# A change to a kernel

A Trainium2 kernel in raw Bass. Each change is traced through the code before it is run; then its result is given, and at the end why.

## The inputs

From the reference program:

~~~python
D_MODEL = 1024
BATCH = 1
SEQ = 512
DEPTH = 1
DEC_BATCH = 8
DEC_SEQ = 1
PAST_LEN = 4096
PAGE_SIZE = 128
MIX_WIDTH = D_MODEL
POOL_WIDTH = MIX_WIDTH // 2
POOL_GROUPS = 4
POOL_GROUP_DIM = POOL_WIDTH // POOL_GROUPS
POOL_WINDOWS = (2, 4, 8, 16)
POOL_BUF = max(POOL_WINDOWS) - 1
MLSTM_WIDTH = MIX_WIDTH - POOL_WIDTH
MLSTM_HEADS = 4
MLSTM_HEAD_DIM = MLSTM_WIDTH // MLSTM_HEADS
MLSTM_CHUNK = 64
N_MEM = 256
CA_HEADS = 4
CA_HEAD_DIM = D_MODEL // CA_HEADS
N_GROUPS = 4
EXPERTS_PER_GROUP = 4
N_EXPERTS = N_GROUPS * EXPERTS_PER_GROUP
TOP_K = 2
D_EXPERT = D_MODEL // 4
ALPHA = (2 * DEPTH) ** 0.25
BETA = (8 * DEPTH) ** -0.25
LN_EPS = 1e-5
GATE_OFF = POOL_WIDTH + 4 * MLSTM_WIDTH
IN_COLS = GATE_OFF + 2 * MLSTM_HEADS
kernel_name = "hymba_pool_mlstm_memxattn_hmoe_step"
F32 = jnp.float32
~~~

The reference program's inputs, by name, type and shape:

~~~text
x_prompt: float32 [1, 512, 1024]
x_sample: float32 [8, 1, 1024]
mem_prompt: float32 [1, 256, 1024]
cache_pool: float32 [1, 8, 15, 512]
state_mlstm_C: float32 [1, 8, 4, 128, 128]
state_mlstm_n: float32 [1, 8, 4, 128]
state_mlstm_m: float32 [1, 8, 4]
cache_mem_k: float32 [1, 8, 256, 4, 256]
cache_mem_v: float32 [1, 8, 256, 4, 256]
emb_ln_g: float32 [1024]
emb_ln_b: float32 [1024]
w_in: float32 [1, 1024, 2568]
b_i: float32 [1, 4]
b_f: float32 [1, 4]
pool_w: float32 [1, 4, 128, 128]
pool_scale: float32 [1, 512]
mlstm_norm_g: float32 [1, 512]
w_out: float32 [1, 1024, 1024]
ln1_g: float32 [1, 1024]
ln1_b: float32 [1, 1024]
ca_wq: float32 [1, 1024, 1024]
ca_wk: float32 [1, 1024, 1024]
ca_wv: float32 [1, 1024, 1024]
ca_wo: float32 [1, 1024, 1024]
ln2_g: float32 [1, 1024]
ln2_b: float32 [1, 1024]
w_gr: float32 [1, 1024, 4]
b_gr: float32 [1, 4]
w_er: float32 [1, 1024, 16]
b_er: float32 [1, 16]
w_gate: float32 [1, 16, 1024, 256]
w_up: float32 [1, 16, 1024, 256]
w_down: float32 [1, 16, 256, 1024]
ln3_g: float32 [1, 1024]
ln3_b: float32 [1, 1024]
~~~

## The kernel

This version passes the check below. Parts that the changes do not touch are left out, as marked.

~~~python
import numpy as np
import concourse.bass as bass
from concourse import mybir
from contextlib import ExitStack
F32 = mybir.dt.float32
BF16 = mybir.dt.bfloat16
U32 = mybir.dt.uint32
I32 = mybir.dt.int32
ALU = mybir.AluOpType
ACT = mybir.ActivationFunctionType
AX = mybir.AxisListType.X
D = 1024
NP_, NS = 512, 8
NTOK = NP_ + NS
TR = 128
NT = 5
SAMPLES = 3
# ... lines 18 to 21 left out
KC = D // 128
# ... lines 23 to 27 left out
NE, NG, EG = 16, 4, 4
DE = 256
C = 128
# ... lines 31 to 54 left out
LW = 3
# ... lines 56 to 59 left out
COLS = 396 + 128
# ... lines 61 to 63 left out
BIG = -3.0e38
NOROW = 4095
def rows_of(t):
    return NS if t == SAMPLES else TR
# ... lines 68 to 84 left out
        for n, lane, count, rank in PASS[p]:
# ... lines 86 to 96 left out
def layer_kernel(nc, a, o):
    (o_xp, o_xs, o_ppool, o_pC, o_pn, o_pm, o_pmk, o_pmv, o_spool, o_sC, o_sn, o_sm) = o
    ctx = ExitStack()
    with ctx:
        def sb(name, shape, dt=F32):
            return ctx.enter_context(nc.sbuf_tensor(name, shape, dt))
        def sem(name):
            return ctx.enter_context(nc.semaphore(name))
# ... lines 105 to 118 left out
        con = sb("con", [128, COLS])
# ... lines 120 to 125 left out
        smp = sb("smp", [128, 2560])
# ... lines 127 to 142 left out
        ps = [ctx.enter_context(nc.psum_tensor(f"ps{i}", [128, 512], F32)) for i in range(8)]
        RING_A, RING_D, MBANK = ps[0:3], ps[3:6], ps[6:8]
        ident = con[:, 0:128]
        invc = con[:, 256:320].rearrange("p (g c) -> p g c", g=4)
        def view(lo, n, pat=None, **kw):
# ... lines 148 to 167 left out
        memn = view(16878, 2048, "p (m d) -> p m d", m=2)
# ... lines 169 to 183 left out
        xturn = view(9376, NT * D, "p (t k q) -> p t k q", t=NT, k=KC)
        xg = view(6304, 3072, "p (s d) -> p s d", s=3)
        picks = view(6304, NT * C, "p (t c) -> p t c", t=NT)
        slots16 = con[:, 396:396 + C]
# ... lines 188 to 213 left out
        rt = smp[0:TR, 0:NT * 100].rearrange("p (t c) -> p t c", t=NT)
        lgT = smp[:, 512:512 + 2 * TR].rearrange("p (b c) -> p b c", b=2)
        Mb16 = sb("Mb16", [TR, NT, NE], BF16)
        dst = sb("dst", [TR, 2, NT], U32)
        tokg = smp[0:TR, 1024:1024 + 2 * LW * NT].rearrange("p (t k w) -> p t k w", t=NT, k=2)
        lists = smp[0:C, 1056:1056 + LW * NE].rearrange("p (e w) -> p e w", w=LW)
        list1 = smp[0:C, 1106:1106 + LW]
        flag = sb("flag", [1, 1], I32)
        turn = smp[0:1, 1001:1005]
        part3 = smp[:, 0:2 * NT].rearrange("p (t q) -> p t q", t=NT)
        mean3, square3 = smp[:, 16:16 + NT], smp[:, 24:24 + NT]
        sortc = smp[:, 2304:2304 + SORTC]
        lists2 = smp[:, 2400:2400 + LW * KCOL].rearrange("p (n w) -> p n w", w=LW)
        idx2 = smp[:, 2446:2446 + KCOL].bitcast(U32)
        chosen = smp[0:1, 2462:2462 + NSORT].bitcast(I32)
        eps = sb("eps", [128, 1])
        act_full, act_free, dve_full, dve_free = sem("act_full"), sem("act_free"), sem("dve_full"), sem("dve_free")
# ... lines 231 to 237 stand in the diff
        x3_centred, x3_scaled, last_ready, x_out, half_out = [sem(s) for s in ("x3_centred", "x3_scaled", "last_ready", "x_out", "half_out")]
        var_ready, rstd_ready = sem("var_ready"), sem("rstd_ready")
        out_done, beta_out = sem("out_done"), sem("beta_out")
        mk_out, mv_out, mask_out = sem("mk_out"), sem("mv_out"), sem("mask_out")
# ... lines 242 to 260 left out
        rt_act, rt_dve = sem("rt_act"), sem("rt_dve")
        mask_ready, dst_ready, lst_zero, lst_out, idx_in = [sem(s) for s in ("mask_ready", "dst_ready", "lst_zero", "lst_out", "idx_in")]
# ... lines 263 to 271 left out
        sortc_in, chosen_ready, idx2_ready, pick_known = [sem(s) for s in ("sortc_in", "chosen_ready", "idx2_ready", "pick_known")]
# ... lines 273 to 276 left out
        x3_in = [sem(f"x3_in{t}") for t in range(NT)]
# ... lines 278 to 314 left out
        def _(pe):
            na, nd = [0], [0]
            def bank_a():
                k = na[0]
                na[0] += 1
                if k >= 3:
                    pe.wait_ge(act_free, k - 2)
                return RING_A[k % 3]
            def bank_d():
                k = nd[0]
                nd[0] += 1
                if k >= 3:
                    pe.wait_ge(dve_free, k - 2)
                return RING_D[k % 3]
            mm = nc.tensor.matmul
# ... lines 330 to 333 left out
            def contract(out, lhs, rhs, n=KC):
                for k in range(n):
                    last = mm(out, lhs(k), rhs(k), start=(k == 0), stop=(k == n - 1))
                return last
            def project(name, cts, src=xT, groups=GRP):
                w = use_block(name)
                for ct in cts:
                    for c0, cn in groups:
                        bk = bank_a()
                        last = contract(bk[:, 0:cn], lambda k: w[:, k, ct * 128:ct * 128 + 128],
# ... lines 344 to 361 stand in the diff
                        else:
                            use_block(name)
                    last = mm(bk[:, :], memT[:, k, m * 128:m * 128 + 128], w[:, k, :], start=(k == 0), stop=(k == KC - 1))
                last.then_inc(act_full, 1)
                used[BI[name]] = (act_full, na[0])
                at["memory", name, m] = na[0]
            def transpose_cache():
                pe.wait_ge(cache_in, 16)
                bk = bank_d()
                n = NS * NPOOL
                for g in range(4):
                    last = nc.tensor.transpose(bk[:, g * n:g * n + n], cache[:, g * 128:g * 128 + 128], ident[0:n, 0:n])
                last.then_inc(dve_full, 1)
            def transpose_keys(m):
                pe.wait_ge(act_free, at["memory", "wk1", m])
                for q in range(2):
                    bk = bank_a()
                    for k in range(4):
                        last = nc.tensor.transpose(bk[:, k * 128:k * 128 + 128], mkn[:, m, (4 * q + k) * 128:(4 * q + k + 1) * 128], ident)
                    last.then_inc(act_full, 1)
            def transpose_x(t, ready, nth=None):
                pe.wait_ge(ready, t + 1 if nth is None else nth + 1)
                n = rows_of(t)
                for q in range(2):
                    bk = bank_a()
                    for k in range(4):
# ... lines 388 to 397 stand in the diff
            transpose_keys(0)
            memory_block("wv0", 1)
            transpose_keys(1)
            transpose_x(0, x0_ready)
            memory_block("wv1", 0)
            for t in (1, 2, 3):
                transpose_x(t, x0_ready)
            memory_block("wv1", 1)
            transpose_cache()
# ... lines 407 to 412 stand in the diff
                    for g in range(4):
                        k = 2 * g + j
                        last = mm(bk[32 * g:32 * g + 32, 0:cn], wg[:, 8 * k:8 * k + 32], xT[:, k, c0:c0 + cn], start=(j == 0), stop=(j == 1))
                last.then_inc(act_full, 1)
            gate_parts = na[0]
            project("q", range(1))
            pe.wait_ge(act_free, gate_parts)
            for c0, cn in GRP:
                bk = bank_a()
                mm(bk[0:36, 0:cn], con[:, 340:376], parts[:, c0:c0 + cn], start=True, stop=True).then_inc(act_full, 1)
            project("q", range(1, 4))
            project("k", range(4))
            qk_groups = na[0]
            w = use_block("v")
            for t in range(NQT):
                bk = bank_d()
                contract(bk[:, :], lambda k: xT[:, k, t * TR:t * TR + TR], lambda k: w[:, k, :]).then_inc(dve_full, 1)
            bk = bank_d()
            for k in range(KC):
                for h in range(H):
                    last = mm(bk[32 * h:32 * h + NS, 0:HD], xT[:, k, NP_:NTOK], w[:, k, h * HD:h * HD + HD], start=(k == 0), stop=(k == KC - 1))
# ... lines 434 to 443 left out
            nc.tensor.transpose(bk[0:NS, 44:48], frow[:, NP_:NTOK], ident[0:4, 0:4]).then_inc(dve_full, 1)
# ... lines 445 to 459 left out
            def scores(h):
                for t in range(NQT):
                    bk = bank_d()
                    mm(bk[:, 0:NP_ - t * TR], kT[:, h, t * TR:t * TR + TR], qT[:, h, t * TR:NP_], start=True, stop=True).then_inc(dve_full, 1)
# ... lines 464 to 528 left out
            for i, g in enumerate((2, 3, 1, 0)):
                pe.wait_ge(dif_done, i + 1)
                for c0, cn in GRP:
                    bk = bank_a()
                    mm(bk[:, 0:cn], poolw[:, g, :], uT[:, g, PADC + c0:PADC + c0 + cn], start=True, stop=True).then_inc(act_full, 1)
# ... lines 534 to 556 left out
            banks = []
            for name in WO:
                banks.append(bank_d())
                w = use_block(name)
                for k in (4, 5, 6, 2, 3, 1, 0):
                    if k == 2:
                        pe.wait_ge(act_free, na[0])
# ... lines 564 to 567 left out
            for name, bk in zip(WO, banks):
                w = wring[:, BI[name] % WR]
                mm(bk[0:TR, :], mixT[:, KC - 1, 0:TR], w[:, KC - 1, :], start=False, stop=True).then_inc(dve_full, 1)
# ... lines 571 to 591 left out
            pe.wait_ge(act_free, at["x2 rows", 2])
# ... lines 593 to 596 left out
            pe.wait_ge(act_free, na[0])
            project("wq0", range(4), groups=GRP[1:2])
            project("wq1", range(4), groups=GRP[1:2])
            pe.wait_ge(act_free, na[0])
# ... lines 601 to 607 left out
            pe.wait_ge(act_free, na[0])
# ... lines 609 to 669 left out
            def transpose_context():
                pe.wait_ge(ctx_copied, 1)
                bk = bank_a()
                for ec in range(2):
                    last = nc.tensor.transpose(bk[:, ec * 256:ec * 256 + 128], ctxs[:, ec * 128:ec * 128 + 128], ident)
                last.then_inc(act_full, 1)
                at["sample context"] = na[0]
            def router(t):
                n = rows_of(t)
                bk = bank_a()
                for j in range(2):
                    for g in range(4):
                        k = 2 * g + j
                        last = mm(bk[32 * g:32 * g + 32, 0:n], wr[:, 20 * k:20 * k + 32], xT[:, k, START[t]:START[t] + n], start=(j == 0), stop=(j == 1))
                last.then_inc(act_full, 1)
                at["router", t] = na[0]
            def router_rows(t, bk=None):
                n = rows_of(t)
                pe.wait_ge(act_free, at["router", t])
                bk = bk or bank_d()
                mm(bk[0:n, 0:20], lgT[:, t % 2, 0:n], con[:, 376:396], start=True, stop=True).then_inc(dve_full, 1)
                at.setdefault(("router rows", t), nd[0])
# ... lines 692 to 699 stand in the diff
                                  start=(i == 0), stop=(i == min(t, NT - 1)))
# ... lines 701 to 715 stand in the diff
            pe.wait_ge(act_free, contexts_early)
            WC = ("wc0", "wc1")
            rows_project(0, WC, ctxT)
            transpose_sample_scores()
            rows_project(1, WC[0:1], ctxT)
            transpose_sample_probs()
            transpose_x(0, x2_ready)
            rows_project(1, WC[1:2], ctxT, lambda: sample_context((0, 1, 2)))
            pe.wait_ge(act_free, at["x2 rows", 0])
# ... lines 725 to 728 left out
            transpose_x(1, x2_ready)
            sample_context((3, 4, 5))
            pe.wait_ge(act_free, at["x2 rows", 1])
            router(1)
            logits_bank = bank_d()
            at["router rows", 1] = nd[0]
# ... lines 735 to 738 left out
            count_choices(0)
            transpose_context()
            def samples_between():
                pe.wait_ge(act_free, at["sample context"])
                rows_samples(WC, ctxT)
            rows_project(4, WC[0:1], ctxT, samples_between)
# ... lines 745 to 771 stand in the diff
            def turn_rows(p):
                if p > 1:
                    pe.wait_ge(xgT_act, p)
                    pe.wait_ge(xgT_dve, p - 1)
                pe.wait_ge(xg_in[p % 3], 16 * -(-p // 3))
                for q in range(2):
                    for j in range(4):
                        kk = 4 * q + j
                        last = nc.tensor.transpose(ps[q][:, j * C:j * C + C], xg[:, p % 3, kk * 128:kk * 128 + 128], ident)
                    last.then_inc(xgT_full, 1)
            def columns(p):
                if len(PASS[p]) == 1:
                    return [(PASS[p][0][0] % WS, 0, C)]
# ... lines 785 to 849 left out
            for i, t in enumerate(LAST_NORM[1:]):
                pe.wait_ge(x3_in[t], 16)
                for q in range(2):
                    for c in range(2):
                        last = mm(ps[2 * i + q][:, :], ident, y_rows[:, t, c, q * 512:q * 512 + 512], start=(c == 0), stop=(c == 1))
                    last.then_inc(sum_full, 1)
        @block.sync
        def _(sp):
# ... lines 858 to 867 left out
                sp.dma_start(kvr[:, n % 3], kv_src[n].rearrange("(m p) h e -> p m (h e)", p=128)).then_inc(kv_in[n % 3], 16)
            def gate_up_load(e, n):
                s = n % WS
                sp.dma_start(gu[s][:, 0], one_expert(gate_w, e)).then_inc(gu_in[s], 16)
# ... lines 872 to 881 stand in the diff
                sp.dma_start(xn[:, t, :], xp[START[t]:START[t] + TR, :]).then_inc(x_in, 16)
            sp.dma_start(xn[0:NS, SAMPLES, :], a["x_sample"][:, 0, :]).then_inc(x_in, 16)
            sp.dma_start(gb[:, 0, :], a["emb_ln_g"].partition_broadcast(128)).then_inc(emb_in, 16)
            sp.dma_start(gb[:, 1, :], a["emb_ln_b"].partition_broadcast(128)).then_inc(emb_in, 16)
            block_load(2)
            sp.dma_start(cache, a["cache_pool"][0].rearrange("b r c -> (b r) c")).then_inc(cache_in, 16)
# ... lines 888 to 937 left out
            with sp.If(over > 0):
                sp.wait_ge(gu_full, NPASS)
                sp.wait_ge(lst_out, 16 * 2 * NT)
# ... lines 941 to 943 left out
                with sp.Fori(0, NE) as e:
# ... lines 945 to 948 left out
                    for c in range(NCH):
# ... lines 950 to 953 left out
                        sp.dma_start(list1.bitcast(U32).unsqueeze(1), lst_e[c * C:c * C + C, bass.ds(e, 1), :]).then_inc(ov_idx, 16)
                sp.wait_ge(ov_go, NE * NCH + 1)
# ... lines 956 to 960 left out
            sp.dma_start(o_xs.rearrange("b one d -> (b one) d"), y_rows[0:NS, SAMPLES, 0, :]).then_inc(x_out, 16)
# ... lines 962 to 977 left out
        def _(act):
            nf = [0]
            steps = [0]
            A = nc.scalar.activation
            def full():
                k = nf[0]
                nf[0] += 1
                act.wait_ge(act_full, k + 1)
                return RING_A[k % 3]
            def link(ins):
# ... lines 988 to 997 stand in the diff
                A(dstn[:, m, hf * 512:hf * 512 + 512], bk[:, :], ACT.Copy).then_inc(act_free, 1)
                act.wait_ge(act_free, nf[0])
                out = (o_pmk if name == "k" else o_pmv)[0, 0].rearrange("(m p) h e -> p m (h e)", p=128)
                act.dma_start(out[:, m, hf * 512:hf * 512 + 512], dstn[:, m, hf * 512:hf * 512 + 512]).then_inc(mk_out if name == "k" else mv_out, 16)
            def take_keys(m):
                for q in range(2):
                    bk = full()
                    A(mkT[:, 4 * q:4 * q + 4, m * 128:m * 128 + 128], bk[:, :].rearrange("p (k c) -> p k c", k=4), ACT.Copy).then_inc(act_free, 1)
            def take_x(t):
                n = rows_of(t)
                for q in range(2):
                    bk = full()
# ... lines 1010 to 1033 left out
            act.wait_ge(small_in, 16 * 13)
# ... lines 1035 to 1038 left out
            act.wait_ge(act_free, nf[0])
# ... lines 1040 to 1044 left out
            A(trow[:, 0:NP_], trow[:, 0:NP_], ACT.Exp, scale=-1.0).then_inc(rows_act, 1)
# ... lines 1046 to 1064 left out
            def take_og(cts):
                for ct in cts:
                    for c0, cn in GRP:
                        bk = full()
                        A(sgT[:, ct, c0:c0 + cn], bk[:, 0:cn], ACT.Exp, scale=-1.0).then_inc(act_free, 1)
            def finish_og(cts):
                act.wait_ge(act_free, nf[0])
                x = sgT[:, cts[0]:cts[1] + 1, :]
                link(A(x, x, ACT.Ln, bias=1.0))
                A(x, x, ACT.Exp, scale=-1.0).then_inc(sig_done, 1)
# ... lines 1075 to 1077 left out
            A(sg8[:, 20:24], sg8[:, 8:12], ACT.Exp, scale=-1.0).then_inc(sgate_exp, 1)
# ... lines 1079 to 1128 left out
            for n in range(NQ):
                bk = full()
                act.wait_ge(nmax_done, n + 1)
                A(Er[:, n % 4, :], bk[:, 0:NM], ACT.Exp, bias=mx4[:, n % 4:n % 4 + 1], accum_out=mx4[:, 4 + n % 4:5 + n % 4]).then_inc(act_free, 1)
# ... lines 1133 to 1141 left out
            A(Es, RING_D[(at["sample scores"] - 1) % 3][0:32, 0:NM], ACT.Exp, bias=mx4[0:32, 0:1], accum_out=mx4[0:32, 4:5]).then_inc(s_exp, 1)
            def take_router(t):
                n = rows_of(t)
                bk = full()
                if t >= 2:
                    act.wait_ge(dve_full, at["router rows", t - 2])
                A(lgT[:, t % 2, 0:n], bk[:, 0:n], ACT.Identity, bias=colv[:, 10:11]).then_inc(act_free, 1)
            def route_exp(n):
                r = rt[0:rows_of(n), n, :]
                act.wait_ge(rt_dve, 2 * n + 1)
                A(r[:, 20:24], r[:, 20:24], ACT.Exp, accum_out=r[:, 92:93]).then_inc(rt_act, 1)
                act.wait_ge(rt_dve, 2 * n + 2)
                A(r[:, 93:94], r[:, 93:94], ACT.Exp).then_inc(rt_act, 1)
# ... lines 1155 to 1161 left out
            def turn_x(t):
                n = rows_of(t)
                act.wait_ge(x2_ready, t + 1)
                A(xturn[0:n, t], xn[0:n, t, :].rearrange("p (q k) -> p k q", k=KC), ACT.Copy).then_inc(x2_turned, 1)
                act.wait_ge(x2_turned, t + 1)
                act.dma_start(x2_d[START[t]:START[t] + n, :], xturn[0:n, t].rearrange("p k q -> p (k q)")).then_inc(x2_out, 16)
# ... lines 1168 to 1174 left out
            route_exp(0)
# ... lines 1176 to 1178 left out
            route_exp(1)
            take_sample_context()
            take_sample_rows(cross_rows)
            at["cross rows"] = nf[0]
# ... lines 1183 to 1185 left out
            take_x(SAMPLES)
            route_exp(2)
            take_router(SAMPLES)
            turn_x(SAMPLES)
# ... lines 1190 to 1197 stand in the diff
                A(xgT[:, p % 3, 0:4, :], ps[0][:, :].rearrange("p (k c) -> p k c", k=4), ACT.Copy).then_inc(xgT_act, 1)
            def expert_exp(p):
                act.wait_ge(gu_full, p + 1)
                if p > 0:
                    act.wait_ge(hh_ready, p)
                A(sgm, GU[p % 2][:, 0:DE], ACT.Exp, scale=-1.0).then_inc(sgm_ready, 1)
            def expert_hidden(p):
                act.wait_ge(hT_full, p + 1)
                A(hT[:, p % 2], HT[p % 2][:, 0:2 * C].rearrange("p (f c) -> p f c", f=2), ACT.Copy).then_inc(hT_ready, 1)
            def expert_out(p):
# ... lines 1208 to 1211 left out
                A(ysb[:, p % 3, 0:512], ps[4][:, :], ACT.Copy, scale=entry(p)[:, 1:2]).then_inc(y_act, 1)
            act.wait_ge(x2_out, 16 * NT)
            for q in range(2):
                act.wait_ge(xgT_full, q + 1)
                last = A(xgT[:, 0, 4 * q:4 * q + 4, :], ps[6 + q][:, :].rearrange("p (k c) -> p k c", k=4), ACT.Copy)
# ... lines 1217 to 1233 left out
            with act.If(over > 0):
                act.wait_ge(y_full, NPASS)
                with act.Fori(0, NE * NCH) as n:
                    act.wait_ge(ov_pe, n * 4 + MULTIPLIED)
                    A(sgm, GU[0][:, 0:DE], ACT.Exp, scale=-1.0).then_inc(ov_sg, 1)
# ... lines 1239 to 1244 left out
            for i, t in enumerate(LAST_NORM):
# ... lines 1246 to 1248 left out
                A(squares[0:n, :], xn[0:n, t, :], ACT.Square, bias=mean3[0:n, t:t + 1], accum_out=square3[0:n, t:t + 1]).then_inc(x3_square, 1)
# ... lines 1250 to 1259 left out
        def _(dve):
            V = nc.vector
            nf = [0]
            steps = [0]
            def full():
                k = nf[0]
                nf[0] += 1
                dve.wait_ge(dve_full, k + 1)
                return RING_D[k % 3]
            def link(ins):
                steps[0] += 1
                ins.then_inc(dve_step, 1)
                dve.wait_ge(dve_step, steps[0])
# ... lines 1273 to 1297 left out
            dve.wait_ge(x_in, 80)
# ... lines 1299 to 1307 left out
            dve.wait_ge(con_in, 16)
# ... lines 1309 to 1335 left out
            dve.wait_ge(dve_free, nf[0])
# ... lines 1337 to 1340 left out
            V.tensor_tensor(sg8[:, 16:20], sg8[:, 24:28], sg8[:, 8:12], ALU.subtract).then_inc(sgate_dif, 1)
# ... lines 1342 to 1356 left out
            dve.wait_ge(dve_free, nf[0])
# ... lines 1358 to 1416 left out
            def pool_diff(g):
# ... lines 1418 to 1430 left out
                V.scalar_tensor_tensor(us, csum[:, g, :], 1.0 / w, us, ALU.mult, ALU.subtract).then_inc(dif_done, 1)
# ... lines 1432 to 1463 left out
            def take_logits(t):
                bk = full()
                n = rows_of(t)
                V.tensor_copy(rt[0:n, t, 0:20], bk[0:n, 0:20]).then_inc(dve_free, 1)
            def residual(t, signal, between=(), meanwhile=None):
                for q in range(2):
                    if q == 1:
                        for step in between:
                            step()
                    bk = full()
                    x = xn[:, t, q * 512:q * 512 + 512]
                    V.scalar_tensor_tensor(x, x, ALPHA, bk[:, :], ALU.mult, ALU.add).then_inc(dve_free, 1)
                    dve.wait_ge(dve_free, nf[0])
                    if q == 0:
                        statistics(t, 0)
                norm(t, signal, first_known=True, meanwhile=meanwhile)
            def residual_samples(rows, signal):
                dve.wait_ge(act_free, at[rows])
                x = xn[0:NS, SAMPLES, :]
                link(V.scalar_tensor_tensor(x, x, ALPHA, mixed_rows if rows == "mixed rows" else cross_rows, ALU.mult, ALU.add))
                norm(SAMPLES, signal)
            dve.wait_ge(gb_in, 32)
# ... lines 1486 to 1492 left out
            dve.wait_ge(dve_free, nf[0])
# ... lines 1494 to 1514 left out
            def finish_probs(n):
                dve.wait_ge(act_free, at["attend", n])
                s = n % 4
                V.reciprocal(mx4[:, 8 + s:9 + s], mx4[:, 4 + s:5 + s]).then_inc(inv_done, 1)
            def sample_scores(b):
                dve.wait_ge(kq_done, b + 1)
                V.tensor_reduce(sS[:, :, 4 * b:4 * b + 4], kvr[:, b % 3].rearrange("p m (h e) -> p m h e", h=4), AX, ALU.add).then_inc(k_used, 1)
# ... lines 1522 to 1532 left out
            for n in range(NQ):
                k = at["attend", n] - 1
                dve.wait_ge(act_full, k + 1)
                V.tensor_reduce(mx4[:, n % 4:n % 4 + 1], RING_A[k % 3][:, 0:NM], AX, ALU.max, negate=True).then_inc(nmax_done, 1)
# ... lines 1537 to 1547 left out
            def sample_softmax():
                bk = full()
                assert nf[0] == at["sample scores"]
                V.tensor_reduce(mx4[0:32, 0:1], bk[0:32, 0:NM], AX, ALU.max, negate=True).then_inc(s_nmax, 1)
                dve.wait_ge(s_exp, 1)
                V.reciprocal(mx4[0:32, 8:9], mx4[0:32, 4:5]).then_inc(dve_free, 1)
                dve.wait_ge(dve_free, nf[0])
# ... lines 1555 to 1562 left out
            def routing(n):
                rows = rows_of(n)
# ... lines 1565 to 1567 left out
            def choose(n):
                rows, r, one = routing(n)
                gmax, m1, m2, acc, first = one["gmax"], one["m1"], one["m2"], one["acc"], one["first"]
                g, e16, gx, og, o1, o2, ein = [r[:, lo:hi] for lo, hi in ((0, 4), (4, 20), (20, 24), (24, 28), (28, 32), (32, 36), (36, 40))]
                O1, O2, tmp = [r[:, lo:lo + 16].rearrange("p (g j) -> p g j", g=NG) for lo in (40, 56, 72)]
                group = og.unsqueeze(2).broadcast_to([rows, NG, EG])
                by_expert = lambda x: x.unsqueeze(1).broadcast_to([rows, NG, EG])
                rank = con[0:rows, 336:340]
                link(V.tensor_reduce(gmax, g, AX, ALU.max))
                V.tensor_scalar(gx, g, gmax, None, ALU.subtract).then_inc(rt_dve, 1)
# ... lines 1578 to 1585 left out
                link(V.scalar_tensor_tensor(ein, o1, BIG, ein, ALU.mult, ALU.add))
                link(V.tensor_reduce(m2, ein, AX, ALU.max))
                V.tensor_scalar(one["xx"], m2, m1, None, ALU.subtract).then_inc(rt_dve, 1)
                link(V.scalar_tensor_tensor(o2, ein, m2, rank, ALU.is_equal, ALU.mult))
                link(V.tensor_reduce(first, o2, AX, ALU.max))
                link(V.tensor_scalar(o2, o2, first, None, ALU.is_equal))
                V.scalar_tensor_tensor(O1, group, acc, by_expert(o1), ALU.is_equal, ALU.mult)
                link(V.scalar_tensor_tensor(O2, group, acc, by_expert(o2), ALU.is_equal, ALU.mult))
                V.tensor_tensor(Mb16[0:rows, n, :], r[:, 40:56], r[:, 56:72], ALU.add).then_inc(mask_ready, 1)
            def gates(n):
                rows, r, one = routing(n)
                pg, xx = one["pg"], one["xx"]
                g1, g2 = [tokg[0:rows, n, k, 1:2] for k in range(2)]
                dve.wait_ge(rt_act, 2 * n + 2)
                link(V.scalar_tensor_tensor(pg, xx, 1.0, pg, ALU.add, ALU.mult))
                link(V.reciprocal(g1, pg))
                link(V.tensor_tensor(g2, g1, xx, ALU.mult))
            total = sort[:, 0:NE]
            def list_rows(n):
                rows, r, one = routing(n)
# ... lines 1606 to 1618 stand in the diff
                V.tensor_copy(dst[0:rows, :, n], r[:, 89:91]).then_inc(dst_ready, 1)
            dve.wait_ge(gb_in, 64)
            def choose_now(n):
                dve.wait_ge(dve_free, nf[0])
                choose(n)
            def list_now(n):
                gates(n)
                list_rows(n)
            residual(0, x2_ready)
            sample_softmax()
# ... lines 1629 to 1643 stand in the diff
                ncol = KCOL + NSORT
                hit = sort[:, 304:304 + NE * ncol].rearrange("p (c e) -> p c e", e=NE)
                names = sort[:, 752:752 + NE * ncol].rearrange("p (c e) -> p c e", e=NE)
                kcol, row0 = sortc[:, 0:ncol], sortc[:, ncol:ncol + KCOL]
                room, mask = sortc[:, ncol + KCOL:ncol + KCOL + NSORT], sortc[:, ncol + KCOL + NSORT:SORTC]
                expert = con[:, 320:336]
                by_rank = lambda x: x.unsqueeze(1).broadcast_to([128, NE, NE])
                by_column = lambda x, n: x.unsqueeze(1).broadcast_to([128, n, NE])
                picked, many = sort[:, 1200:1200 + ncol], sort[:, 1232:1232 + NE]
                link(V.scalar_tensor_tensor(key, total, float(NE), expert, ALU.mult, ALU.add))
                link(V.tensor_tensor(key, key, mask, ALU.mult))
                link(V.tensor_tensor(above, by_rank(key), key.unsqueeze(2).broadcast_to([128, NE, NE]), ALU.is_gt))
                link(V.tensor_reduce(rank, above, AX, ALU.add))
                link(V.tensor_tensor(hit, by_column(rank, ncol), kcol.unsqueeze(2).broadcast_to([128, ncol, NE]), ALU.is_equal))
                link(V.tensor_tensor(names[:, :, :], hit, by_column(expert, ncol), ALU.mult))
                link(V.tensor_reduce(picked, names, AX, ALU.add))
# ... lines 1660 to 1662 left out
                link(V.tensor_tensor(counted, hit[:, KCOL:ncol], by_column(total, NSORT), ALU.mult))
# ... lines 1664 to 1667 left out
                V.tensor_copy(flag[0:1, 0:1], rank[0:1, 0:1]).then_inc(flag_ready, 1)
            sort_experts()
            GU = ps[2:4]
            def expert_in(p):
                dve.wait_ge(xgT_full, 2 * p + 2)
                V.tensor_copy(xgT[:, p % 3, 4:8, :], ps[1][:, :].rearrange("p (k c) -> p k c", k=4)).then_inc(xgT_dve, 1)
            def expert_hidden(p):
# ... lines 1675 to 1679 left out
                V.reciprocal(sgm, sgm).then_inc(hsteps, 1)
# ... lines 1681 to 1684 left out
            def expert_out(p):
# ... lines 1686 to 1689 left out
                V.tensor_scalar(ysb[:, p % 3, 512:D], ps[5][:, :], entry(p)[:, 1:2], None, ALU.mult).then_inc(y_dve, 1)
# ... lines 1691 to 1698 left out
            with dve.If(over > 0):
                for i in range(3):
                    dve.wait_ge(y_out[i], 16 * (NPASS // 3))
                with dve.Fori(0, NE * NCH) as n:
                    dve.wait_ge(ov_pe, n * 4 + TURNED)
                    V.tensor_copy(xgT[:, 0, 0:4, :], ps[0][:, :].rearrange("p (k c) -> p k c", k=4)).then_inc(ovs, 1)
                    V.tensor_copy(xgT[:, 0, 4:8, :], ps[1][:, :].rearrange("p (k c) -> p k c", k=4)).then_inc(ov_dve, 1)
# ... lines 1706 to 1708 left out
                    V.reciprocal(sgm, sgm).then_inc(ovs, 1)
# ... lines 1710 to 1714 left out
                    V.tensor_copy(hT[:, 0], ps[6][:, 0:2 * C].rearrange("p (f c) -> p f c", f=2)).then_inc(ov_dve, 1)
                    dve.wait_ge(ov_pe, n * 4 + DONE)
                    V.tensor_scalar(ysb[:, 0, 0:512], ps[4][:, :], list1[:, 1:2], None, ALU.mult).then_inc(ovs, 1)
                    V.tensor_scalar(ysb[:, 0, 512:D], ps[5][:, :], list1[:, 1:2], None, ALU.mult).then_inc(ov_dve, 1)
                    dve.wait_ge(ov_out, n * 16 + 16)
            dve.wait_ge(gb_in, 96)
            dve.wait_ge(xa_ready, NT)
            for i, t in enumerate(LAST_NORM):
# ... lines 1723 to 1728 left out
                for q in range(2):
                    lo, hi = q * 512, q * 512 + 512
# ... lines 1731 to 1735 left out
                    V.tensor_tensor_reduce(out=x[:, lo:hi], in0=x[:, lo:hi], in1=total_q, scale=1.0, scalar=0.0,
                                           op0=ALU.add, op1=ALU.add, accum_out=part3[0:n, t, q:q + 1]).then_inc(row_parts, 1)
# ... lines 1738 to 1742 left out
                V.reciprocal(r, r).then_inc(x3_rstd, 1)
                if i in (0, NT - 1):
                    dve.wait_ge(x3_centred, i + 1)
                    dve.wait_ge(x3_rstd, i + 1)
                    for lo, hi in ((0, D),) if i == 0 else ((0, 512), (512, D)):
                        V.scalar_tensor_tensor(centred[:, lo:hi], centred[:, lo:hi], r, gb[0:n, 1, lo:hi], ALU.mult, ALU.add).then_inc(last_ready, 1)
        @block.gpsimd
        def _(pool):
            G = nc.gpsimd
            steps = [0]
            def link(ins):
                steps[0] += 1
                ins.then_inc(pool_step, 1)
                pool.wait_ge(pool_step, steps[0])
# ... lines 1757 to 1762 left out
            col = lambda ap: ap.rearrange("(c one) -> c one", one=1)
            pool.dma_start(colv[0:4, 8:9], col(a["b_i"][0])).then_inc(small_in, 16)
            pool.dma_start(colv[32:36, 9:10], col(a["b_f"][0])).then_inc(small_in, 16)
            pool.dma_start(colv[0:4, 10:11], col(a["b_gr"][0])).then_inc(small_in, 16)
            pool.dma_start(colv[4:20, 10:11], col(a["b_er"][0])).then_inc(small_in, 16)
            for g in range(4):
                pool.dma_start(colv[:, g:g + 1], col(a["pool_scale"][0, g * 128:g * 128 + 128])).then_inc(small_in, 16)
                pool.dma_start(colv[:, 4 + g:5 + g], col(a["mlstm_norm_g"][0, g * 128:g * 128 + 128])).then_inc(small_in, 16)
# ... lines 1771 to 1787 left out
            pool.dma_start(poolw[:, :, :], a["pool_w"][0].rearrange("g c e -> c g e")).then_inc(small_in, 16)
# ... lines 1789 to 1794 left out
            for w in (0, 2):
                G.iota(tokz[:, :, :, w].bitcast(I32), pattern=[[0, R // 128], [0, NE]], base=NOROW, channel_multiplier=0).then_inc(memset_done, 1)
# ... lines 1797 to 1871 left out
            def norm_vectors(gname, bname):
                pool.dma_start(gb[:, 0, :], a[gname][0].partition_broadcast(128)).then_inc(gb_in, 16)
                pool.dma_start(gb[:, 1, :], a[bname][0].partition_broadcast(128)).then_inc(gb_in, 16)
# ... lines 1875 to 1888 left out
            pool.wait_ge(x1_ready, NT)
# ... lines 1890 to 1893 left out
            pool.dma_start(sortc, a["consts"][:, SORT0:SORT0 + SORTC]).then_inc(sortc_in, 16)
            pool.dma_start(sq2_d, qs2).then_inc(sq2_out, 16)
            for b in range(NS):
# ... lines 1897 to 1899 left out
                G.tensor_tensor(x, x, qb[:, b % 4:b % 4 + 1].broadcast_to([128, 2, D]), ALU.mult).then_inc(kq_done, 1)
# ... lines 1901 to 1903 left out
            for w, second in ((0, 0), (2, NTOK)):
                G.iota(tokg[:, 0:SAMPLES, :, w].bitcast(I32), pattern=[[TR, SAMPLES], [second, 2]], base=0, channel_multiplier=1).then_inc(tok_ready, 1)
                for t in (SAMPLES, 4):
                    G.iota(tokg[:, t, :, w].bitcast(I32), pattern=[[second, 2]], base=START[t], channel_multiplier=1).then_inc(tok_ready, 1)
            pool.wait_ge(tok_ready, 6)
            def scatter_lists(n):
                pool.wait_ge(dst_ready, n + 1)
                m = rows_of(n)
                for k in range(2):
                    pool.indirect_dma_start(out=lst_d, out_offset=bass.IndirectOffsetOnAxis(ap=dst[0:m, k, n:n + 1], axis=0),
                                            in_=tokg[0:m, n, k, :].bitcast(U32), in_offset=None).then_inc(lst_out, 16)
            for t in range(3):
# ... lines 1916 to 1924 stand in the diff
            def list_load(p):
                i = p - NFULL
                pool.indirect_dma_start(out=lists2[:, i, :].bitcast(U32), out_offset=None, in_=lst_d,
                                        in_offset=bass.IndirectOffsetOnAxis(ap=idx2[:, i:i + 1], axis=0)).then_inc(lists_in[p % 3], 16)
# ... lines 1929 to 1940 left out
            pool.wait_ge(x2_out, 16 * NT)
# ... lines 1942 to 1995 left out
~~~

## The check

Each version is built for the chip and then run in the instruction-level simulator with its race detector on. The run must end, and the outputs must be finite and agree with the reference within bounds. A version can fail by a data race, a semaphore race, a deadlock, NaN or inf, wrong values, a read of memory that it has not written, or a refusal by the build. The simulator fills memory that was never written with NaN and refuses most reads of bytes that still belong to an earlier tile.

## Change 1, to the kernel above

~~~diff
--- before.py
+++ after.py
@@ -231,7 +231,7 @@
         dve_step, act_step, pool_step = sem("dve_step"), sem("act_step"), sem("pool_step")
         mem_in = [sem(f"mem_in{m}") for m in range(2)]
         wk_in = [sem(f"wk_in{q}") for q in range(3)]
-        con_in, x_in, gb_in, small_in, cache_in = [sem(s) for s in ("con_in", "x_in", "gb_in", "small_in", "cache_in")]
+        ident_in, con_in, x_in, gb_in, small_in, cache_in = [sem(s) for s in ("ident_in", "con_in", "x_in", "gb_in", "small_in", "cache_in")]
         wgr_in, st_in, emb_in = sem("wgr_in"), sem("st_in"), sem("emb_in")
         blk_in = [sem(f"blk_in{i}") for i in range(WR)]
         x0_ready, x1_ready, x2_ready, rows_out = sem("x0_ready"), sem("x1_ready"), sem("x2_ready"), sem("rows_out")
@@ -344,18 +344,19 @@
                                         lambda k: src[:, k, c0:c0 + cn])
                         last.then_inc(act_full, 1)
                 used[BI[name]] = (act_full, na[0])
-            pe.wait_ge(con_in, 16)
-            for m in range(2):
+            pe.wait_ge(ident_in, 16)
+            def turn_memory(m, banks):
                 pe.wait_ge(mem_in[m], 16)
                 for q in range(2):
-                    bk = bank_a() if q == 0 else bank_d()
                     for k in range(4):
-                        last = nc.tensor.transpose(bk[:, k * 128:k * 128 + 128], memn[:, m, (4 * q + k) * 128:(4 * q + k + 1) * 128], ident)
+                        last = nc.tensor.transpose(banks[q][:, k * 128:k * 128 + 128], memn[:, m, (4 * q + k) * 128:(4 * q + k + 1) * 128], ident)
                     last.then_inc(act_full if q == 0 else dve_full, 1)
-            def memory_block(name, m):
+            def memory_block(name, m, between=None):
                 w = wring[:, 0] if name == "wk0" else use_block(name)
                 bk = bank_a()
                 for k in range(KC):
+                    if k == 5 and between:
+                        between()
                     if name == "wk0" and m == 0 and k % 2 == 0:
                         if k < 6:
                             pe.wait_ge(wk_in[k // 2], 16)
@@ -388,10 +389,14 @@
                         last = nc.tensor.transpose(bk[:, k * n:k * n + n], xn[0:n, t, (4 * q + k) * 128:(4 * q + k + 1) * 128], ident[0:n, 0:n])
                     last.then_inc(act_full, 1)
                 at["x2 rows", t] = na[0]
-            for m in range(2):
-                pe.wait_ge(act_free, m + 1)
-                pe.wait_ge(dve_free, m + 1)
-                memory_block("wk0", m)
+            turn_memory(0, (bank_a(), bank_d()))
+            second = (bank_a(), bank_d())
+            pe.wait_ge(act_free, 1)
+            pe.wait_ge(dve_free, 1)
+            memory_block("wk0", 0, lambda: turn_memory(1, second))
+            pe.wait_ge(act_free, 2)
+            pe.wait_ge(dve_free, 2)
+            memory_block("wk0", 1)
             for m in range(2):
                 memory_block("wk1", m)
             memory_block("wv0", 0)
@@ -407,6 +412,7 @@
             transpose_x(4, x0_ready)
             pe.wait_ge(act_free, na[0])
             pe.wait_ge(wgr_in, 48)
+            pe.wait_ge(con_in, 16)
             for c0, cn in GRP:
                 bk = bank_a()
                 for j in range(2):
@@ -692,8 +698,8 @@
             def count_choices(n):
                 pe.wait_ge(mask_ready, n + 1)
                 bk = bank_d()
-                for t in range(n, n + (2 if n == NT - 1 else 1)):
-                    m = rows_of(min(t, NT - 1))
+                for t in range(n, NT + 1 if n == SAMPLES else n + 1):
+                    m = TR
                     for i in range(min(t + 1, NT)):
                         ni = rows_of(i)
                         last = mm(bk[0:m, t * NE:t * NE + NE], (trib if i == t else onesb)[0:ni, 0:m], Mb16[0:ni, i, :],
@@ -701,15 +707,18 @@
                 last.then_inc(dve_full, 1)
             def pick_rows(t):
                 n = rows_of(t)
-                pe.wait_ge(dst_ready, t + 1)
+                pe.wait_ge(pick_known, {0: 1, 1: 2, 2: 3, 4: 4, SAMPLES: 5}[t])
                 pe.wait_ge(x2_turned, t + 1)
                 for q in range(2):
                     if t == 0:
                         mm(ps[6 + q][:, :], ident, con[:, 128:129].broadcast_to([128, 512]), start=True, stop=False)
                     for j in range(4):
-                        last = mm(ps[6 + q][:, j * C:j * C + C], xturn[0:n, t, 4 * q + j, :], picks[0:n, t, :], start=False, stop=(t == NT - 1 and j == 3))
-                    if t == NT - 1:
+                        last = mm(ps[6 + q][:, j * C:j * C + C], xturn[0:n, t, 4 * q + j, :], picks[0:n, t, :], start=False, stop=(t == SAMPLES and j == 3))
+                    if t == SAMPLES:
                         last.then_inc(xgT_full, 1)
+            def spare():
+                pe.wait_ge(act_free, na[0] - 2)
+                return RING_A[na[0] % 3]
             def keep_running(bank, n):
                 for _ in range(n):
                     mm(bank[:, 0:336], ident, con[:, 0:336], start=True, stop=True)
@@ -745,27 +754,30 @@
             transpose_x(2, x2_ready)
             pe.wait_ge(act_free, at["x2 rows", 2])
             router(2)
-            count_choices(1)
             router_rows(2)
             rows_project(4, WC[1:2], ctxT, lambda: transpose_x(SAMPLES, x2_ready))
             for name in WC:
                 used[BI[name]] = (dve_full, nd[0])
             pe.wait_ge(act_free, na[0])
             router(SAMPLES)
+            count_choices(1)
+            pick_rows(0)
             router_rows(SAMPLES)
             count_choices(2)
-            pick_rows(0)
-            pick_rows(1)
+            keep_running(spare(), 2)
             transpose_x(4, x2_ready)
+            keep_running(spare(), 2)
             pe.wait_ge(act_free, na[0])
             router(4)
+            keep_running(spare(), 1)
             router_rows(4)
+            pick_rows(1)
             pick_rows(2)
-            count_choices(3)
-            keep_running(RING_A[na[0] % 3], 5)
-            count_choices(4)
-            pick_rows(3)
+            keep_running(spare(), 4)
+            count_choices(SAMPLES)
+            keep_running(spare(), 3)
             pick_rows(4)
+            pick_rows(SAMPLES)
             pe.wait_ge(dve_free, nd[0])
             pe.wait_ge(act_free, na[0])
             GU, YB, HT = ps[2:4], ps[4:6], ps[6:8]
@@ -872,10 +884,12 @@
                 sp.dma_start(gu[s][:, 1], one_expert(up_w, e)).then_inc(gu_in[s], 16)
             def down_load(e, n):
                 sp.dma_start(dn[n % WS], one_expert(down_w, e)).then_inc(dn_in[n % WS], 16)
-            for m in range(2):
+            def memory_load(m):
                 sp.dma_start(memn[:, m, :], a["mem_prompt"][0, m * 128:m * 128 + 128, :]).then_inc(mem_in[m], 16)
+            memory_load(0)
             for q in range(4):
                 sp.dma_start(wring[:, 0, 2 * q:2 * q + 2, :], BLOCKS[0][1][:, 2 * q:2 * q + 2, :]).then_inc(wk_in[q] if q < 3 else blk_in[0], 16)
+            memory_load(1)
             block_load(1)
             xp = a["x_prompt"][0]
             for t in PROMPT:
@@ -988,10 +1002,11 @@
                 steps[0] += 1
                 ins.then_inc(act_step, 1)
                 act.wait_ge(act_step, steps[0])
-            act.dma_start(con[:, :], a["consts"][:, 0:COLS]).then_inc(con_in, 16)
+            act.dma_start(ident, a["consts"][:, 0:128]).then_inc(ident_in, 16)
             for m in range(2):
                 bk = full()
                 A(memT[:, 0:4, m * 128:m * 128 + 128], bk[:, :].rearrange("p (k c) -> p k c", k=4), ACT.Copy).then_inc(act_free, 1)
+            act.dma_start(con[:, 128:COLS], a["consts"][:, 128:COLS]).then_inc(con_in, 16)
             def take_memory(name, hf, m):
                 dstn = mkn if name == "k" else mv
                 bk = full()
@@ -1190,8 +1205,12 @@
             take_x(4)
             take_router(4)
             turn_x(4)
-            route_exp(3)
-            route_exp(4)
+            act.wait_ge(rt_dve, 2 * SAMPLES + 1)
+            for t in (SAMPLES, 4):
+                last = A(rt[:, t, 20:24], rt[:, t, 20:24], ACT.Exp, accum_out=rt[:, t, 92:93])
+            last.then_inc(rt_act, 1)
+            act.wait_ge(rt_dve, 2 * SAMPLES + 2)
+            A(rt[:, SAMPLES:NT, 93:94], rt[:, SAMPLES:NT, 93:94], ACT.Exp).then_inc(rt_act, 1)
             GU, HT = ps[2:4], ps[6:8]
             def expert_in(p):
                 act.wait_ge(xgT_full, 2 * p + 1)
@@ -1606,13 +1625,10 @@
                 bk = full()
                 tmp = r[:, 72:88]
                 last = V.scalar_tensor_tensor(tmp, bk[0:rows, n * NE:(n + 1) * NE], float(NE), con[0:rows, 320:336], ALU.mult, ALU.add)
-                if n == NT - 1:
-                    last = V.tensor_copy(total, bk[:, NT * NE:(NT + 1) * NE])
                 last.then_inc(dve_free, 1)
-                V.tensor_tensor(r[:, 95:96], r[:, 40:41], r[:, 56:57], ALU.add).then_inc(pick_known, 1)
+                link(V.tensor_tensor(r[:, 95:96], r[:, 40:41], r[:, 56:57], ALU.add))
                 dve.wait_ge(dve_free, nf[0])
-                dve.wait_ge(pick_known, n + 1)
-                V.tensor_scalar(picks[0:rows, n, :], slots16[0:rows, :], tmp[:, 0:1], r[:, 95:96], ALU.is_equal, ALU.mult)
+                V.tensor_scalar(picks[0:rows, n, :], slots16[0:rows, :], tmp[:, 0:1], r[:, 95:96], ALU.is_equal, ALU.mult).then_inc(pick_known, 1)
                 both = r[:, 40:72].rearrange("p (k e) -> p k e", k=2)
                 link(V.tensor_tensor(both, both, tmp.unsqueeze(1).broadcast_to([rows, 2, NE]), ALU.mult))
                 link(V.tensor_reduce(r[:, 89:91], both, AX, ALU.add))
@@ -1629,15 +1645,70 @@
             residual(1, x2_ready, between=(take_sample_probs,))
             residual(2, x2_ready, between=(lambda: take_logits(0), lambda: choose_now(0), lambda: take_logits(1), lambda: choose_now(1)))
             list_now(0)
-            residual(4, x2_ready, between=(lambda: residual_samples("cross rows", x2_ready), lambda: list_now(1),
-                                           lambda: take_logits(2), lambda: choose_now(2)), meanwhile=lambda: gates(2))
+            V.memset(rt[:, SAMPLES, :], 0.0)
+            residual(4, x2_ready, between=(lambda: residual_samples("cross rows", x2_ready), lambda: take_logits(2), lambda: choose_now(2)),
+                     meanwhile=lambda: gates(1))
+            list_rows(1)
             take_logits(SAMPLES)
-            list_rows(2)
-            choose_now(SAMPLES)
+            list_now(2)
             take_logits(4)
-            choose_now(4)
-            list_now(SAMPLES)
-            list_now(4)
+            dve.wait_ge(dve_free, nf[0])
+            def choose_last():
+                r = rt[:, SAMPLES:NT, :]
+                col = lambda i: r[:, :, i]
+                wide = lambda i: r[:, :, i:i + 1].broadcast_to([TR, 2, EG])
+                gmax, m1, acc, xx, first = 88, 89, 91, 93, 94
+                g, gx, og, o1, o2, ein = [r[:, :, lo:hi] for lo, hi in ((0, 4), (20, 24), (24, 28), (28, 32), (32, 36), (36, 40))]
+                e16, O1, O2, tmp = [r[:, :, lo:lo + 16].rearrange("p t (g j) -> p t g j", g=NG) for lo in (4, 40, 56, 72)]
+                group = og.unsqueeze(3).broadcast_to([TR, 2, NG, EG])
+                by_expert = lambda x: x.unsqueeze(2).broadcast_to([TR, 2, NG, EG])
+                rank = con[:, 336:340].unsqueeze(1).broadcast_to([TR, 2, EG])
+                link(V.tensor_reduce(col(gmax), g, AX, ALU.max))
+                V.tensor_tensor(gx, g, wide(gmax), ALU.subtract).then_inc(rt_dve, 1)
+                dve.wait_ge(rt_dve, 2 * SAMPLES + 1)
+                link(V.scalar_tensor_tensor(og, gx, 0.0, rank, ALU.is_equal, ALU.mult))
+                link(V.tensor_reduce(col(acc), og, AX, ALU.max))
+                link(V.tensor_tensor(og, og, wide(acc), ALU.is_equal))
+                link(V.tensor_tensor(tmp, group, e16, ALU.mult))
+                link(V.tensor_reduce(ein, tmp.rearrange("p t g j -> p t j g"), AX, ALU.add))
+                link(V.tensor_reduce(col(m1), ein, AX, ALU.max))
+                link(V.tensor_tensor(ein, ein, wide(m1), ALU.subtract))
+                link(V.scalar_tensor_tensor(o1, ein, 0.0, rank, ALU.is_equal, ALU.mult))
+                link(V.tensor_reduce(col(first), o1, AX, ALU.max))
+                link(V.tensor_tensor(o1, o1, wide(first), ALU.is_equal))
+                link(V.scalar_tensor_tensor(ein, o1, BIG, ein, ALU.mult, ALU.add))
+                link(V.tensor_reduce(col(acc), ein, AX, ALU.max))
+                V.tensor_copy(col(xx), col(acc)).then_inc(rt_dve, 1)
+                link(V.tensor_tensor(o2, ein, wide(acc), ALU.is_equal))
+                link(V.tensor_tensor(o2, o2, rank, ALU.mult))
+                link(V.tensor_reduce(col(first), o2, AX, ALU.max))
+                link(V.tensor_tensor(o2, o2, wide(first), ALU.is_equal))
+                V.tensor_tensor(O1, group, by_expert(o1), ALU.mult)
+                link(V.tensor_tensor(O2, group, by_expert(o2), ALU.mult))
+                V.tensor_tensor(Mb16[:, SAMPLES:NT, :], r[:, :, 40:56], r[:, :, 56:72], ALU.add).then_inc(mask_ready, 1)
+            def list_last():
+                r = rt[:, SAMPLES:NT, :]
+                pg, xx = r[:, :, 92:93], r[:, :, 93:94]
+                g1, g2 = [tokg[:, SAMPLES:NT, k, 1:2] for k in range(2)]
+                tmp = r[:, :, 72:88]
+                dve.wait_ge(rt_act, 2 * SAMPLES + 2)
+                link(V.scalar_tensor_tensor(pg, xx, 1.0, pg, ALU.add, ALU.mult))
+                link(V.reciprocal(g1, pg))
+                V.tensor_tensor(g2, g1, xx, ALU.mult)
+                link(V.tensor_tensor(r[:, :, 95:96], r[:, :, 40:41], r[:, :, 56:57], ALU.add))
+                bk = full()
+                link(V.scalar_tensor_tensor(tmp, bk[:, SAMPLES * NE:NT * NE].rearrange("p (t e) -> p t e", t=2), float(NE),
+                                            con[:, 320:336].unsqueeze(1).broadcast_to([TR, 2, NE]), ALU.mult, ALU.add))
+                V.tensor_scalar(picks[:, 4, :], slots16, tmp[:, 1, 0:1], r[:, 1, 95:96], ALU.is_equal, ALU.mult).then_inc(pick_known, 1)
+                V.tensor_scalar(picks[0:NS, SAMPLES, :], slots16[0:NS, :], tmp[0:NS, 0, 0:1], r[0:NS, 0, 95:96], ALU.is_equal, ALU.mult).then_inc(pick_known, 1)
+                V.tensor_copy(total, bk[:, NT * NE:(NT + 1) * NE]).then_inc(dve_free, 1)
+                dve.wait_ge(dve_free, nf[0])
+                both = r[:, :, 40:72].rearrange("p t (k e) -> p t k e", k=2)
+                link(V.tensor_tensor(both, both, tmp.unsqueeze(2).broadcast_to([TR, 2, 2, NE]), ALU.mult))
+                link(V.tensor_reduce(r[:, :, 89:91], both, AX, ALU.add))
+                V.tensor_copy(dst[:, :, SAMPLES:NT], r[:, :, 89:91].rearrange("p t k -> p k t")).then_inc(dst_ready, 2)
+            choose_last()
+            list_last()
             def sort_experts():
                 dve.wait_ge(sortc_in, 16)
                 key, above, rank = sort[:, 16:32], sort[:, 32:288].rearrange("p (e f) -> p e f", f=NE), sort[:, 288:304]
@@ -1916,9 +1987,8 @@
                 norm_rstd(t)
             scatter_lists(0)
             norm_rstd(SAMPLES)
-            scatter_lists(1)
             norm_rstd(4)
-            for n in range(2, NT):
+            for n in range(1, NT):
                 scatter_lists(n)
             pool.wait_ge(lst_out, 16 * 2 * NT)
             pool.dma_start(lists.bitcast(U32), lst_e[0:C, :, :]).then_inc(idx_in, 16)
~~~

### Trace

1. The diff in its order:
   - a new semaphore `ident_in`.
   - `turn_memory(m, banks)` replaces the memory transposes, and `memory_block` gains `between`, called at k=5.
   - the prologue takes banks A0/D0 and A1/D1 by name.
   - `con_in` is waited for before the gate matmuls.
   - `count_choices` covers t=3,4,5 when n is SAMPLES, with m=128.
   - `pick_rows` waits on `pick_known`; its group stops at SAMPLES.
   - `spare()` chooses a RING_A bank for filler matmuls, and the tail order changes.
   - sp loads memn[1] after wk0.
   - act loads `con` in two pieces.
   - act does the last two routing exps together.
   - `list_rows` moves the `pick_known` increment.
   - dve gains `V.memset(rt[:, SAMPLES, :])`, `choose_last` and `list_last`.
   - pool reorders the scatters.

2. Prologue banks. turn_memory(0) uses A0 and D0 and takes act_full and dve_full to 1. `second` is A1 and D1. PE waits for act_free 1 and dve_free 1, then wk0 block 0 takes A2 (k=2 < 3, so no wait). At k=5 turn_memory(1) writes A1/D1, raising act_full and dve_full to 2; the block's end makes act_full 3. ACT's `full()` calls expect 1, 2, 3 with banks A0, A1, A2. The open group in A2 shares no bank with the transposes, so the order matches.

3. Who writes `con`? Columns 0:128 come under `ident_in`, columns 128:524 under `con_in`. Early transposes read only `ident`, after `ident_in` 16. The printed PE readers of later columns (340:376, 376:396, 0:336, 128:129) all follow PE's `con_in` wait, and DVE has `dve.wait_ge(con_in, 16)`. The two DMAs touch disjoint columns and have separate semaphores.

4. count_choices(3): t=3 runs i=0..3 into columns 48:64, t=4 runs i=0..4 into 64:80, t=5 runs i=0..4 into 80:96 with `onesb`. Each group completes before the next starts. Mb16[0:8,3] is used for i=3. The wait is mask_ready 4: choose(0..2) gives 3 and choose_last gives the fourth. PE reads both mask tiles after one instruction wrote both.

5. `spare()`: with na groups issued, the next bank last held group na-3, whose release is act_free na-2. That is exactly the wait. Filler writes raise no act_full, and the next real group on that bank is issued by the same PE, so no engine reads filler.

6. pick_rows: pick_known is raised by list_rows(0), (1), (2) to 1, 2, 3, then by tile 4 to 4 and SAMPLES to 5. The map {0:1, 1:2, 2:3, 4:4, 3:5} agrees. PE calls it in the order 0, 1, 2, 4, 3; the start is at 0 and the stop at 3. dst_ready reaches 3, then 5 by the increment of 2, which covers the pool's waits for 4 and 5.

7. The memset covers rt columns 300:400 of `smp` on 128 partitions. take_logits(SAMPLES) later overwrites rows 0:8, columns 0:20, in the same engine's order, so rows 8:128 hold finite zeros for the batched ops. Whether some left-out view still lives in those columns cannot be told from the printed lines.

8. Shapes: `group` and `by_expert(...)` are [128,2,4,4], a partition and three free dims. The reduce of `tmp.rearrange("p t g j -> p t j g")` gives [128,2,4], equal to `ein`. VectorE reads one PSUM operand in list_last's `bk`, which is legal.

9. Semaphore counts between ACT and DVE: choose(0..2) leave rt_dve at 6 and route_exp(0..2) leave rt_act at 6. choose_last raises rt_dve to 7 at `gx` and 8 at `xx`. ACT waits for 7, runs two exps with one increment (rt_act 7), waits for 8, and exps column 93 (rt_act 8). list_last waits for 8. Nothing deadlocks.

10. Which columns does ACT write after rt_dve 7? The line is `A(rt[:, t, 20:24], rt[:, t, 20:24], ACT.Exp, accum_out=rt[:, t, 92:93])` for t=3 and t=4. It overwrites 20:24 in place. In choose_last, `gx` is (20, 24) of the same `r = rt[:, SAMPLES:NT, :]`.

11. Does DVE still use `gx` after releasing ACT? After `V.tensor_tensor(gx, ...).then_inc(rt_dve, 1)` comes `dve.wait_ge(rt_dve, 2 * SAMPLES + 1)`, then `link(V.scalar_tensor_tensor(og, gx, 0.0, rank, ALU.is_equal, ALU.mult))`. Both engines wait for the same value, 7. From there ACT writes rt[:,3:5,20:24] and DVE reads the same bytes.

12. Could any wait order them? ACT's exp would have to wait for a DVE increment after the `og` read, or DVE's read would have to come after rt_act 7 (with wrong values then, since exp(0)=1 is not 0). ACT's next rt_dve wait is for 8, after the exps. DVE's next rt_act wait is for 8, in list_last. The dve_step increment from `link` is not waited on by ACT in the printed lines. The Trainium skill's architecture overview says engines run in parallel and are ordered only through semaphores, so the pair is unordered on every schedule.

13. The later hand-over is handled differently: `acc` (91) is copied to `xx` (93), and `o2` compares against `acc`, so ACT's in-place exp of 93 touches nothing DVE still reads. Column 92 (`pg`) is first read after rt_act 8. Only `gx` lacks this separation.

14. Could something fail first? The prologue, bank and count checks above closed. In the simulator the `og` read may or may not get the old values; if the exp landed first, `og` would be wrong too. The detector should name the SBUF overlap of the ACT write with the DVE read of rt columns 20:24 in tiles 3 and 4, since it is present in every run. The forecast is a data race.

Verdict before the run: it fails with a data race (chance of passing: 5 in 100).

### Result

The version failed with a data race.

~~~text
RaceCondition: Single-core race (core 0)
WRITE(smp) without proper synchronization with prior op READ(smp) which is DVE instruction #520, but this WRITE is only synchronized with DVE instructions through #519.
Prior Instruction I-4880 : DVE TensorScalarPtr wait:S[rt_dve]>=7 out=[dt.float32@smp_set+324:[[2560, 128], [100, 2], [1, 4]]] in=[dt.float32@smp_set+320:[[2560, 128], [100, 2], [1, 4]], 0, dt.float32@con_set+336:[[524, 128], [0, 2], [1, 4]]] op0=AluOpType.is_equal reverse0=False op1=AluOpType.mult reverse1=False apply_transpose=False is_tensor_scalar_addr=False is_scalar_tensor_tensor=True is_tensor_tensor_scan=False negate_second_output=False  update:S[dve_step]++1
Current Instruction I-3777 : ACT Activation wait:S[rt_dve]>=7 out=[dt.float32@smp_set+320:[[2560, 128], [1, 4]], dt.float32@smp_set+392:[[2560, 128], [1, 1]]] in=[dt.float32@smp_set+320:[[2560, 128], [1, 4]], 0, 1, 0] func=ActivationFunctionType.Exp 
~~~

## Trying a fix

Steps 10 to 12 found it: DVE I-4880 (#520) reads `gx` at smp+320, while ACT I-3777's Exp overwrites those bytes; both wait for rt_dve 7, covering DVE only through #519. The increment must ride on the `og` read, with `gx` linked before it.

~~~diff
--- before.py
+++ after.py
@@ -1665,7 +1665,7 @@
                 rank = con[:, 336:340].unsqueeze(1).broadcast_to([TR, 2, EG])
                 link(V.tensor_reduce(col(gmax), g, AX, ALU.max))
-                V.tensor_tensor(gx, g, wide(gmax), ALU.subtract).then_inc(rt_dve, 1)
+                link(V.tensor_tensor(gx, g, wide(gmax), ALU.subtract))
+                V.scalar_tensor_tensor(og, gx, 0.0, rank, ALU.is_equal, ALU.mult).then_inc(rt_dve, 1)
                 dve.wait_ge(rt_dve, 2 * SAMPLES + 1)
-                link(V.scalar_tensor_tensor(og, gx, 0.0, rank, ALU.is_equal, ALU.mult))
                 link(V.tensor_reduce(col(acc), og, AX, ALU.max))
                 link(V.tensor_tensor(og, og, wide(acc), ALU.is_equal))
~~~

ACT's wait for rt_dve 7 now covers the `og` read, which itself follows the linked `gx` write. DVE's own wait for 7 makes `og` ready for its reduce. One dve_step and one rt_dve increment remain, so the counts hold and no circular wait appears. The remaining risk is a fault later in `list_last`, the scatters or the experts, where this run never arrived, including any left-out view that the batched rows touch. Chance of passing: 85 in 100.

The patched version passed the check.

The pass confirms the cause and, with it, the counts and the later lines that the first run had not reached; the patched version was not run on a chip. The patch cures the fault. It gives up only the overlap of ACT's exponentials with the `og` instruction. The increment need not ride on the `og` read, so the "must" of the try is too strong. Another place would be `og` itself: comparing `g` with `wide(gmax)` and then multiplying by `rank`, as `o2` does, leaves `gx` to ACT alone. That form was not run.

## Why change 1 failed

The rule comes from the Trainium skill's architecture overview: engines run in parallel and are ordered only by semaphores. A chip is exposed too: if the exp lands first, the group maximum's 0 becomes 1, `is_equal` with 0.0 misses it, and the routing goes wrong. How often that happens was not measured. The old `route_exp` also works in place; the lines of `choose` that would show its protection are left out.

The trace in hindsight. The forecast of a data race was right, and steps 10 to 12 decided it. Step 12 limited itself to printed lines about `dve_step`; the message's "only synchronized with DVE instructions through #519" settles that doubt. Step 7 left open whether an omitted view lives in columns 300:400, and the patched version, which keeps that memset and passes, settles it for the check. It also keeps the bank, `pick_known` and `rt_act` counts of steps 2, 5, 6 and 9.

To carry over. When one engine releases a buffer to another engine that writes it, look for any access to that buffer by the first engine after the releasing increment. Each such access needs a semaphore wait that orders it against the write. A wait of both engines for the same value does not order what follows the two waits.
